# Second natural-layout projection moved ahead of the paired projections, with the gating input spilled to DRAM and each X hi/lo pair held in one tile

A Trainium2 kernel in Tile, reviewed for correctness before it was run.

## The reference

~~~python
import jax, jax.numpy as jnp
from jax import lax
import numpy as np
D_MODEL = 1024
BATCH = 1
SEQ = 1024
DEPTH = 1
CHUNK = 128
PLE_DIM = 256
A_HEADS = 8
A_HEAD_DIM = 64
A_WIDTH = A_HEADS * A_HEAD_DIM
B_GROUPS = 4
B_GROUP_DIM = 128
B_WIDTH = B_GROUPS * B_GROUP_DIM
C_GROUPS = 8
C_GROUP_DIM = 64
C_WIDTH = C_GROUPS * C_GROUP_DIM
CONV_WIDTH = 31
N_BRANCHES = 3
LN_EPS = 1e-5
DEEPNORM_ALPHA = (2 * DEPTH) ** 0.25
DEEPNORM_BETA = (8 * DEPTH) ** -0.25
IN_SIZES = (A_WIDTH, A_WIDTH, A_WIDTH, B_WIDTH, B_WIDTH, C_WIDTH, C_WIDTH, C_WIDTH,
            N_BRANCHES * D_MODEL, D_MODEL)
IN_WIDTH = sum(IN_SIZES)
kernel_name = "hybrid_gmlp_fnet_conformer_deepnorm"
def _standardize(x):
    xf = x.astype(jnp.float32)
    mu = jnp.mean(xf, axis=-1, keepdims=True)
    var = jnp.mean(jnp.square(xf - mu), axis=-1, keepdims=True)
    return ((xf - mu) * lax.rsqrt(var + LN_EPS)).astype(x.dtype)
def _layer_norm(x, g, b):
    return _standardize(x) * g + b
def _spatial_gating(u, v, ln_g, ln_b, w_s, b_s):
    u = jax.nn.gelu(u)
    v = _layer_norm(jax.nn.gelu(v), ln_g, ln_b)
    bsz, seq, _ = v.shape
    n_chunks = seq // CHUNK
    vh = v.reshape(bsz, n_chunks, CHUNK, A_HEADS, A_HEAD_DIM)
    mixed = jnp.einsum('hqk,bnkhd->bnqhd', w_s, vh) + jnp.transpose(b_s)[:, :, None]
    return u * mixed.reshape(bsz, seq, A_WIDTH)
def _fourier_mix(z):
    bsz, seq, _ = z.shape
    zg = z.astype(jnp.float32).reshape(bsz, seq, B_GROUPS, B_GROUP_DIM)
    f = jnp.fft.fftn(zg, axes=(1, 3), norm='ortho')
    return jnp.real(f).reshape(bsz, seq, B_WIDTH).astype(z.dtype)
def _conv_module(val, glu_gate, conv_w, conv_b, ln_g, ln_b):
    h = val * jax.nn.sigmoid(glu_gate)
    h = lax.conv_general_dilated(
        h, conv_w[:, None, :].astype(h.dtype), window_strides=(1,), padding='SAME',
        dimension_numbers=('NWC', 'WIO', 'NWC'),
        feature_group_count=C_WIDTH) + conv_b
    bsz, seq, _ = h.shape
    hg = _standardize(h.reshape(bsz, seq, C_GROUPS, C_GROUP_DIM))
    h = hg.reshape(bsz, seq, C_WIDTH) * ln_g + ln_b
    return jax.nn.silu(h)
def _layer(x, p_i, w_in, b_in, a_ln_g, a_ln_b, a_ws, a_bs, c_conv_w, c_conv_b,
           c_ln_g, c_ln_b, w_pa, w_pb, w_pc, w_out, b_out, w_ple, ln_g, ln_b):
    bsz, seq, _ = x.shape
    proj = x @ w_in + b_in
    split_points = [int(s) for s in np.cumsum(IN_SIZES)[:-1]]
    (a_u, a_v, a_g, b_z, b_g, c_val, c_glu, c_g, merge, ple_g) = jnp.split(
        proj, split_points, axis=-1)
    y_a = _spatial_gating(a_u, a_v, a_ln_g, a_ln_b, a_ws, a_bs) * jax.nn.silu(a_g)
    y_b = _fourier_mix(b_z) * jax.nn.silu(b_g)
    y_c = _conv_module(c_val, c_glu, c_conv_w, c_conv_b, c_ln_g, c_ln_b) * jax.nn.silu(c_g)
    gates = jax.nn.sigmoid(merge).reshape(bsz, seq, N_BRANCHES, D_MODEL)
    merged = (gates[:, :, 0] * (y_a @ w_pa)
              + gates[:, :, 1] * (y_b @ w_pb)
              + gates[:, :, 2] * (y_c @ w_pc))
    mix = merged @ w_out + b_out
    ple = jax.nn.sigmoid(ple_g) * (p_i @ w_ple)
    return _layer_norm(DEEPNORM_ALPHA * x + mix + ple, ln_g, ln_b)
def setup_inputs(seed: int = 0) -> dict:
    key = jax.random.key(seed)
    ks = jax.random.split(key, 24)
    f32 = jnp.float32
    def nrm(k, shape, scale):
        return jax.random.normal(k, shape, f32) * scale
    return {
        "x": nrm(ks[0], (BATCH, SEQ, D_MODEL), 1.0),
        "p": nrm(ks[1], (DEPTH, BATCH, SEQ, PLE_DIM), 1.0),
        "w_in": nrm(ks[2], (DEPTH, D_MODEL, IN_WIDTH), D_MODEL ** -0.5),
        "b_in": nrm(ks[3], (DEPTH, IN_WIDTH), 0.02),
        "a_ln_g": 1.0 + nrm(ks[4], (DEPTH, A_WIDTH), 0.02),
        "a_ln_b": nrm(ks[5], (DEPTH, A_WIDTH), 0.02),
        "a_ws": nrm(ks[6], (DEPTH, A_HEADS, CHUNK, CHUNK), CHUNK ** -0.5),
        "a_bs": 1.0 + nrm(ks[7], (DEPTH, A_HEADS, CHUNK), 0.1),
        "c_conv_w": nrm(ks[8], (DEPTH, CONV_WIDTH, C_WIDTH), CONV_WIDTH ** -0.5),
        "c_conv_b": nrm(ks[9], (DEPTH, C_WIDTH), 0.02),
        "c_ln_g": 1.0 + nrm(ks[10], (DEPTH, C_WIDTH), 0.02),
        "c_ln_b": nrm(ks[11], (DEPTH, C_WIDTH), 0.02),
        "w_pa": nrm(ks[12], (DEPTH, A_WIDTH, D_MODEL), DEEPNORM_BETA * A_WIDTH ** -0.5),
        "w_pb": nrm(ks[13], (DEPTH, B_WIDTH, D_MODEL), DEEPNORM_BETA * B_WIDTH ** -0.5),
        "w_pc": nrm(ks[14], (DEPTH, C_WIDTH, D_MODEL), DEEPNORM_BETA * C_WIDTH ** -0.5),
        "w_out": nrm(ks[15], (DEPTH, D_MODEL, D_MODEL), DEEPNORM_BETA * D_MODEL ** -0.5),
        "b_out": nrm(ks[16], (DEPTH, D_MODEL), 0.02),
        "w_ple": nrm(ks[17], (DEPTH, PLE_DIM, D_MODEL), DEEPNORM_BETA * PLE_DIM ** -0.5),
        "ln_g": 1.0 + nrm(ks[18], (DEPTH, D_MODEL), 0.02),
        "ln_b": nrm(ks[19], (DEPTH, D_MODEL), 0.02),
    }
def reference(x, p, w_in, b_in, a_ln_g, a_ln_b, a_ws, a_bs, c_conv_w, c_conv_b,
              c_ln_g, c_ln_b, w_pa, w_pb, w_pc, w_out, b_out, w_ple, ln_g, ln_b):
    for i in range(DEPTH):
        x = _layer(x, p[i], w_in[i], b_in[i], a_ln_g[i], a_ln_b[i], a_ws[i], a_bs[i],
                   c_conv_w[i], c_conv_b[i], c_ln_g[i], c_ln_b[i], w_pa[i], w_pb[i],
                   w_pc[i], w_out[i], b_out[i], w_ple[i], ln_g[i], ln_b[i])
    return x
_first_inputs = setup_inputs
def setup_inputs(seed=0):
    import zlib
    import numpy as np
    out = dict(_first_inputs(seed))
    spreads = {}
    factors = {'b_in': 8.0,
     'a_ln_g': 8.0,
     'a_ln_b': 8.0,
     'a_bs': 8.0,
     'c_conv_b': 8.0,
     'c_ln_g': 8.0,
     'c_ln_b': 8.0,
     'b_out': 3.543,
     'ln_g': 2.905,
     'ln_b': 2.842}
    for name, (base, spread) in spreads.items():
        noise = np.random.default_rng([zlib.crc32(name.encode()), seed]).standard_normal(out[name].shape)
        drawn = base * np.exp(spread * noise) if base else spread * noise
        out[name] = __import__('jax').numpy.asarray(drawn.astype(out[name].dtype))
    for name, factor in factors.items():
        out[name] = (out[name] * factor).astype(out[name].dtype)
    return out
_narrow_inputs = setup_inputs
def setup_inputs(seed=0):
    out = dict(_narrow_inputs(seed))
    wider = {'a_ln_g': 9.08, 'a_ln_b': 8.39, 'c_ln_g': 7.58, 'c_ln_b': 7.65, 'ln_g': 3.27, 'ln_b': 3.27}
    for name, times in wider.items():
        mean = out[name].mean()
        out[name] = (mean + times * (out[name] - mean)).astype(out[name].dtype)
    return out
_drawn_inputs = setup_inputs
def setup_inputs(seed=0):
    import zlib
    import numpy as np
    out = dict(_drawn_inputs(seed))
    spreads = {}
    factors = {}
    for name, (base, spread) in spreads.items():
        noise = np.random.default_rng([zlib.crc32(name.encode()), seed]).standard_normal(out[name].shape)
        drawn = base * np.exp(spread * noise) if base else spread * noise
        out[name] = __import__('jax').numpy.asarray(drawn.astype(out[name].dtype))
    for name, factor in factors.items():
        out[name] = (out[name] * factor).astype(out[name].dtype)
    return out
~~~

## The kernel before

This version passed the check below.

~~~python
from contextlib import ExitStack
import numpy as np
import concourse.bass as bass
import concourse.tile as tile
from concourse import mybir
from concourse._compat import with_exitstack
F32 = mybir.dt.float32
BF16 = mybir.dt.bfloat16
F32R = mybir.dt.float32r
AF = mybir.ActivationFunctionType
ALU = mybir.AluOpType
P = 128
SEQ = 1024
DM = 1024
KT = DM // P
NPT = SEQ // P
EPS = 1e-5
ALPHA = 2.0 ** 0.25
TAPS = 31
HALF = 512
AHEAD = 300
AHEAD4 = 60
AU, AV, AG, BZ, BG, CV, CGL, CG, MG, PG = 0, 4, 8, 12, 16, 20, 24, 28, 32, 56
C_BIN, C_CW, C_CB, C_LG, C_LB, C_END = 0, 64, 188, 192, 196, 200
R_BZ, R_AV, R_AG, R_AB, R_PG, R_BO, R_LG, R_LB = 0, 512, 1024, 1536, 2048, 3072, 4096, 5120
P1, P2, P3, P4, P5, P6, P7 = range(7)
SIDES = {
    P1: ((0, 0),), P2: ((0, 1),), P4: ((1, 1),), P7: ((0, 0), (1, 0)),
}
@with_exitstack
def hybrid_layer(
    ctx: ExitStack,
    tc: tile.TileContext,
    xT: bass.AP,
    x: bass.AP,
    pT: bass.AP,
    w_in: bass.AP,
    w_p: bass.AP,
    w_out: bass.AP,
    w_ple: bass.AP,
    wsT: bass.AP,
    a_bs: bass.AP,
    colp: bass.AP,
    rowp: bass.AP,
    tabs: bass.AP,
    out: bass.AP,
):
    nc = tc.nc
    const = ctx.enter_context(tc.tile_pool(name="const", bufs=1))
    rawp = ctx.enter_context(tc.tile_pool(name="rawp", bufs=9))
    hip = ctx.enter_context(tc.tile_pool(name="hip", bufs=6))
    lop = ctx.enter_context(tc.tile_pool(name="lop", bufs=6))
    s2 = ctx.enter_context(tc.tile_pool(name="s2", bufs=12))
    st = ctx.enter_context(tc.tile_pool(name="st", bufs=8))
    bigp = ctx.enter_context(tc.tile_pool(name="bigp", bufs=6))
    psp = ctx.enter_context(tc.tile_pool(name="psp", bufs=8, space=bass.MemoryType.PSUM))
    def bank():
        return psp.tile([P, HALF], F32, name="ps", tag="ps")
    def big(shape, dt=F32, name="big"):
        return bigp.tile([P, *shape], dt, name=name, tag="big")
    def tmp(dt=F32, name="t2"):
        return s2.tile([P, HALF], dt, name=name, tag="s2")
    def rawt():
        return rawp.tile([P, HALF], F32, name="raw", tag="raw")
    def split(hi, lo, src):
        nc.scalar.copy(out=hi, in_=src)
        nc.vector.tensor_tensor(out=lo, in0=src, in1=hi.bitcast(F32), op=ALU.subtract)
    def load(src):
        raw = rawt()
        nc.sync.dma_start(out=raw, in_=src)
        return raw
    def split_w(raw):
        hi = hip.tile([P, HALF], F32R, name="hi", tag="hi")
        lo = lop.tile([P, HALF], F32R, name="lo", tag="lo")
        split(hi, lo, raw)
        return hi, lo
    def load_split(src):
        with tc.high_priority(AHEAD):
            return split_w(load(src))
    def row(t, off):
        n = t.shape[-1]
        nc.sync.dma_start(out=t, in_=rowp[0:1, off:off + n].broadcast_to([P, n]))
        return t
    def mm3(ps, s, m, first, last, more=False):
        (sh, sl), (mh, ml) = s, m
        nc.tensor.matmul(ps, lhsT=sh, rhs=mh, start=first, stop=False, skip_group_check=more)
        nc.tensor.matmul(ps, lhsT=sh, rhs=ml, start=False, stop=False, skip_group_check=more)
        nc.tensor.matmul(ps, lhsT=sl, rhs=mh, start=False, stop=last, skip_group_check=more)
    def sub(pair, *idx):
        return tuple(t[idx] for t in pair)
    def add(o, a, b):
        nc.vector.tensor_tensor(out=o, in0=a, in1=b, op=ALU.add)
    def subt(o, a, b):
        nc.vector.tensor_tensor(out=o, in0=a, in1=b, op=ALU.subtract)
    def mul(o, a, b):
        nc.vector.tensor_tensor(out=o, in0=a, in1=b, op=ALU.mult)
    def store(dst, src):
        nc.sync.dma_start(out=dst, in_=src)
    def dram(name, *shape):
        return tc.dram_tile([*shape], F32, name=name)
    d_ple = [[dram(f"d_ple{n}_{h}", P, HALF) for h in range(2)] for n in range(NPT)]
    d_z = [dram(f"d_z{n}", P, HALF) for n in range(NPT)]
    d_mix = dram("d_mix", 4, P, SEQ)
    d_res = [[dram(f"d_res{n}_{h}", P, HALF) for h in range(2)] for n in range(NPT)]
    d_y = {b: [[dram(f"d_y{b}{i}_{h}", P, HALF) for h in range(2)] for i in range(4)] for b in "ac"}
    d_g = {b: [[dram(f"d_g{b}{i}_{h}", P, HALF) for h in range(2)] for i in range(4)] for b in "bc"}
    d_gate = [[[dram(f"d_gate{b}_{d}_{h}", P, HALF) for h in range(2)] for d in range(KT)] for b in range(3)]
    warm = tmp(BF16, "warm")
    nc.vector.memset(warm, 0.0)
    wps = bank()
    for _ in range(8):
        nc.tensor.matmul(wps, lhsT=warm[:, :P], rhs=warm, start=True, stop=True)
    eps_t = const.tile([P, 1], F32, name="eps_t")
    nc.vector.memset(eps_t, EPS)
    mhalf = const.tile([P, 1], F32, name="mhalf")
    nc.vector.memset(mhalf, -0.5)
    cen = const.tile([P, 2, P], F32R, name="cen")
    bsT = const.tile([P, 4, P], F32, name="bsT")
    col = const.tile([P, C_END], F32, name="col")
    part1 = ExitStack()
    xq = part1.enter_context(tc.tile_pool(name="xq", bufs=1))
    def xtile(name):
        return xq.tile([P, HALF], F32R, name=name, tag=name)
    XN = {P1: "b11", P2: "b21", P3: "b22", P4: "t4", P5: "t1", P6: "t2", P7: "t3"}
    X = {p: [(xtile(f"{XN[p]}h{k}"), xtile(f"{XN[p]}l{k}")) for k in range(4)] for p in (P3, P4, P7, P6, P5, P2, P1)}
    pts = [(big([1024], F32R, "ph"), big([1024], F32R, "pl")) for _ in range(2)]
    wpl = {}
    for hf in range(2):
        for k in range(2):
            if hf == 0:
                for i in range(2):
                    cs = slice(i * HALF, (i + 1) * HALF)
                    raw = load(pT[k][:, cs])
                    if i == 0:
                        wraw = load(w_ple[hf][:, k * HALF:(k + 1) * HALF])
                    split(pts[k][0][:, cs], pts[k][1][:, cs], raw)
                    if i == 0:
                        wpl[hf, k] = split_w(wraw)
            else:
                wpl[hf, k] = load_split(w_ple[hf][:, k * HALF:(k + 1) * HALF])
    nc.sync.dma_start(out=col, in_=colp)
    def x_block(k, half, hf):
        return load(xT[half * 4 + k][:, hf * HALF:(hf + 1) * HALF])
    def ple_pass(hf):
        for n in range(NPT):
            b = bank()
            for k in range(2):
                mm3(b, sub(pts[k], slice(None), slice(n * P, (n + 1) * P)), wpl[hf, k], k == 0, k == 1)
            t = tmp(name="zp")
            nc.scalar.copy(out=t, in_=b)
            store(d_ple[n][hf], t)
    def plus(dst, src):
        nc.gpsimd.dma_start(out=dst, in_=src, accum_op=ALU.add)
    def natural_unit(blocks, row1, row2, sink, between=lambda p, k: None):
        bx = [bank() for _ in range(4)]
        by = None
        keep = {}
        chain = {}
        def sides(p):
            with tc.high_priority(AHEAD):
                if p in (P5, P6, P3):
                    if p == P5:
                        for k in range(4):
                            if k % 2 == 0:
                                pair = big([2, HALF], name="a21")
                            chain[k] = pair[:, k % 2]
                            nc.sync.dma_start(out=chain[k], in_=blocks(1, 0, k))
                    j, kh = {P5: (1, 1), P6: (0, 0), P3: (0, 1)}[p]
                    raws = [chain[k] for k in range(4)]
                    for k in range(4):
                        plus(raws[k], blocks(j, kh, k))
                else:
                    srcs = [[blocks(j, kh, k) for j, kh in SIDES[p]] for k in range(4)]
                    raws = [load(s[0]) for s in srcs]
                    for i in range(1, len(SIDES[p])):
                        for k in range(4):
                            plus(raws[k], srcs[k][i])
                return [split_w(r) for r in raws]
        def product(p, banks, first):
            ws = sides(p)
            for k in range(4):
                between(p, k)
                for n in range(4):
                    xs = sub(X[p][k], slice(None), slice(n * P, (n + 1) * P))
                    mm3(banks[n], xs, ws[k], first and k == 0, k == 3, not first)
        def kept(what, rows):
            for n in range(4):
                keep[what, n] = tmp(name=what)
                if rows[1] > 0:
                    add(keep[what, n], bx[n], rows[0])
                else:
                    subt(keep[what, n], bx[n], rows[0])
        product(P1, bx, True)
        kept("p1", (row1, 1))
        by = [bank() for _ in range(4)]
        product(P2, by, True)
        for n in range(4):
            t = keep["p1", n]
            add(t, by[n], t)
            sink(0, n, t)
        bz = [bank() for _ in range(4)]
        product(P5, bz, True)
        product(P6, bx, False)
        kept("u2", (row1, 1))
        product(P7, bx, False)
        kept("u3", (row2, -1))
        for n in range(4):
            t = keep["u3", n]
            add(t, bz[n], t)
            sink(1, n + 4, t)
        product(P4, bx, False)
        for n in range(4):
            t = tmp(name="c21")
            subt(t, bx[n], row2)
            sink(1, n, t)
        product(P3, bz, False)
        for n in range(4):
            t = keep["u2", n]
            add(t, bz[n], t)
            sink(0, n + 4, t)
    def quad_first(k, p, half, hf):
        raw = x_block(k, half, hf)
        split(*X[p][k], raw)
    def quad_rest(k):
        b11, b12 = x_block(k, 0, 0), x_block(k, 0, 1)
        t1 = rawt()
        subt(t1, b11, b12)
        split(*X[P5][k], t1)
        b22 = x_block(k, 1, 1)
        split(*X[P3][k], b22)
        subt(b12, b22, b12)
        split(*X[P7][k], b12)
        t2 = b11
        nc.vector.scalar_tensor_tensor(out=t2, in0=t1, scalar=-1.0, in1=b22, op0=ALU.mult, op1=ALU.subtract)
        split(*X[P6][k], t2)
        b21 = x_block(k, 1, 0)
        t4 = t1
        nc.vector.scalar_tensor_tensor(out=t4, in0=t2, scalar=-1.0, in1=b21, op0=ALU.mult, op1=ALU.subtract)
        split(*X[P4][k], t4)
    ple_pass(0)
    for k in range(4):
        quad_first(k, P1, 0, 0)
    ple_pass(1)
    rows1 = row(big([1024], name="row"), R_BZ)
    rows2 = row(big([1024], name="row"), R_AG)
    wsr = [load(wsT[:, h * HALF:(h + 1) * HALF]) for h in range(2)]
    wsp = (big([1024], F32R, "wsh"), big([1024], F32R, "wsl"))
    for h in range(2):
        split(wsp[0][:, h * HALF:(h + 1) * HALF], wsp[1][:, h * HALF:(h + 1) * HALF], wsr[h])
    for h in range(2):
        nc.sync.dma_start(
            out=bsT[h * 64:(h + 1) * 64],
            in_=a_bs.rearrange("(j two) q -> two j q", two=2)[h:h + 1].broadcast_to([64, 4, P]),
        )
    ctab = [load(tabs[2][:, 512:1024])]
    for i in range(2):
        nc.vector.tensor_copy(out=cen[:, i], in_=ctab[0][:, 256 + i * P:256 + (i + 1) * P])
    def mean_rstd(s):
        mv = st.tile([P, 2], F32, name="mv", tag="mv")
        nc.vector.bn_aggr(out=mv, in_=s.rearrange("p a b -> p (a b)"))
        r = st.tile([P, 1], F32, name="var", tag="var")
        nc.vector.tensor_scalar(r, mv[:, 1:2], EPS, None, op0=ALU.add)
        r2 = st.tile([P, 1], F32, name="rstd", tag="rstd")
        nc.gpsimd.tensor_tensor(out=r2, in0=r, in1=mhalf, op=ALU.pow)
        return mv[:, 0:1], r2
    def affine(v, mu, r, g, b):
        nc.vector.scalar_tensor_tensor(out=v, in0=v, scalar=mu, in1=g, op0=ALU.subtract, op1=ALU.mult)
        nc.vector.scalar_tensor_tensor(out=v, in0=v, scalar=r, in1=b, op0=ALU.mult, op1=ALU.add)
    mixq = []
    ready = []
    def mix_v(n, v):
        vs = tmp(F32R, "vh"), tmp(F32R, "vl")
        split(*vs, v)
        ready.append((n, vs))
        if len(ready) > 1:
            mix_mms(*ready.pop(0))
    def mix_mms(n, vs):
        m = tmp(name="mx").rearrange("p (j q) -> p j q", j=4)
        for jp in range(2):
            b = bank()
            for jj in range(2):
                j = 2 * jp + jj
                mm3(b[:, jj * 256:(jj + 1) * 256], sub(vs, slice(None), slice(j * P, (j + 1) * P)),
                    sub(wsp, slice(None), slice(j * 256, (j + 1) * 256)), True, True)
            bv = b.rearrange("p (j h q) -> p j h q", j=2, h=2)
            for h in range(2):
                ps = slice(h * 64, (h + 1) * 64)
                nc.scalar.copy(out=m[ps, 2 * jp:2 * jp + 2], in_=bv[ps, :, h])
        add(m, m, bsT)
        store(d_mix[:, :, n * P:(n + 1) * P].rearrange("j p q -> p j q"), m)
    def sink_zv(j, n, t):
        if j == 0:
            store(d_z[n], t)
            return
        nc.scalar.activation(out=t, in_=t, func=AF.Gelu_apprx_tanh, scale=-1.0)
        s = st.tile([P, 1, 6], F32, name="bns", tag="bns")
        nc.vector.bn_stats(out=s[:, 0], in_=t)
        mu, r = mean_rstd(s)
        affine(t, mu, r, rows2[:, :HALF], rows2[:, HALF:])
        mixq.append(lambda: mix_v(n, t))
    def between_zv(p, k):
        if p == P1:
            quad_first(k, P2, 1, 0)
        elif p == P2:
            quad_rest(k)
        elif p in (P4, P3) and k > 0 and mixq:
            mixq.pop(0)()
    def blocks_zv(j, kh, k):
        u = (BZ, AV)[j] + 2 * kh + k // 2
        return w_in[u][:, (k % 2) * HALF:(k % 2 + 1) * HALF]
    natural_unit(blocks_zv, rows1[:, :HALF], rows1[:, HALF:], sink_zv, between_zv)
    bgq = []
    def bg():
        if mixq:
            mixq.pop(0)()
        elif ready:
            mix_mms(*ready.pop(0))
        elif bgq:
            bgq.pop(0)()
    class Pair:
        def __init__(self, ct1, ct2, sink1, sink2):
            self.ct, self.sink = (ct1, ct2), (sink1, sink2)
        def block(self, j, kh):
            return w_in[self.ct[j]][:, kh * HALF:(kh + 1) * HALF]
        def side(self, p):
            with tc.high_priority(AHEAD):
                if p == P1:
                    self.a11, self.a12 = load(self.block(0, 0)), load(self.block(0, 1))
                    self.a21, self.a22 = load(self.block(1, 0)), load(self.block(1, 1))
                    return split_w(self.a11)
                if p == P2:
                    return split_w(self.a12)
                if p == P4:
                    return split_w(self.a22)
                if p == P7:
                    plus(self.a11, self.block(1, 0))
                    return split_w(self.a11)
                plus(self.a21, {P5: self.block(1, 1), P6: self.block(0, 0), P3: self.block(0, 1)}[p])
                return split_w(self.a21)
        def product(self, p, b, first):
            wh, wl = self.side(p)
            for k in range(4):
                ks = slice(k * P, (k + 1) * P)
                mm3(b, (wh[:, ks], wl[:, ks]), X[p][k], first and k == 0, k == 3, not first)
            bg()
        def keep(self, name):
            t = tmp(name=name)
            nc.scalar.copy(out=t, in_=self.x)
            return t
        def steps(self, p):
            if p == P1:
                self.x = bank()
                self.product(P1, self.x, True)
                self.p1 = self.keep("p1")
            elif p == P2:
                y = bank()
                self.product(P2, y, True)
                add(self.p1, y, self.p1)
                self.sink[0](0, self.p1)
            elif p == P5:
                self.z = bank()
                self.product(P5, self.z, True)
            elif p == P6:
                self.product(P6, self.x, False)
                self.u2 = self.keep("u2")
            elif p == P7:
                self.product(P7, self.x, False)
                u3 = self.keep("u3")
                add(u3, self.z, u3)
                self.sink[1](1, u3)
            elif p == P4:
                self.product(P4, self.x, False)
                self.sink[1](0, self.x)
            elif p == P3:
                self.product(P3, self.z, False)
                add(self.u2, self.z, self.u2)
                self.sink[0](1, self.u2)
    def act(dst, src, func, ct, sign):
        nc.scalar.activation(out=dst, in_=src, func=func, bias=col[:, ct:ct + 1], scale=sign)
    def in_sbuf(j, hf):
        return (j, hf) != (1, 0)
    def gate_sink(j, ct, func, dst):
        def sink(hf, src):
            t = src if in_sbuf(j, hf) else tmp(name="gate")
            act(t, src, func, ct, -1.0 if j else 1.0)
            store(dst[hf], t)
        return sink
    def two_gates(ct, func, d1, d2):
        return Pair(ct, ct + 1, gate_sink(0, ct, func, d1), gate_sink(1, ct + 1, func, d2))
    def product_pair(ct1, ct2, f2, then):
        got = {}
        def sink1(hf, src):
            got[0, hf] = src
            if (1, hf) in got:
                then(hf, src, got[1, hf])
        def sink2(hf, src):
            t = src if in_sbuf(1, hf) else tmp(name="f2")
            act(t, src, f2, ct2, -1.0)
            got[1, hf] = t
            if (0, hf) in got:
                then(hf, got[0, hf], t)
        return Pair(ct1, ct2, sink1, sink2)
    def a_pair(j):
        def then(hf, u, g):
            act(u, u, AF.Gelu_apprx_tanh, AU + j, 1.0)
            mul(u, u, g)
            m = load(d_mix[j][:, hf * HALF:(hf + 1) * HALF])
            mul(u, u, m)
            store(d_y["a"][j][hf], u)
        return product_pair(AU + j, AG + j, AF.Silu, then)
    acc = [None] * 4
    hc = [None] * 4
    def c_pair(i):
        hc[i] = big([1024], F32, "h")
        def then(hf, v, s):
            nc.vector.scalar_tensor_tensor(
                out=hc[i][:, hf * HALF:(hf + 1) * HALF], in0=v, scalar=col[:, CV + i:CV + i + 1], in1=s,
                op0=ALU.add, op1=ALU.mult)
            done.append(hf)
            if len(done) == 2:
                acc[i] = big([1024], F32, "acc")
                mid = TAPS // 2
                for t in [mid, *(t for t in range(TAPS) if t != mid)]:
                    bgq.append(lambda t=t: tap(i, t))
                for s in finish(i):
                    bgq.append(s)
        done = []
        return product_pair(CV + i, CGL + i, AF.Sigmoid, then)
    def tap(i, t):
        w = col[:, C_CW + i * TAPS + t:C_CW + i * TAPS + t + 1]
        o = t - TAPS // 2
        h = hc[i]
        if o == 0:
            nc.vector.tensor_scalar(acc[i], h, w, col[:, C_CB + i:C_CB + i + 1], op0=ALU.mult, op1=ALU.add)
            return
        a, b = max(0, -o), SEQ - max(0, o)
        nc.vector.scalar_tensor_tensor(
            out=acc[i][:, a:b], in0=h[:, a + o:b + o], scalar=w, in1=acc[i][:, a:b], op0=ALU.mult, op1=ALU.add)
    def finish(i):
        pairs, sq2 = {}, {}
        def half(hf):
            return acc[i][:, hf * HALF:(hf + 1) * HALF]
        def split_c(hf):
            pairs[hf] = tmp(F32R, "ch"), tmp(F32R, "cl")
            split(*pairs[hf], half(hf))
        def center(hf):
            hi, lo = pairs[hf]
            b = bank()
            nc.tensor.matmul(b, lhsT=cen[:, 0], rhs=hi, start=True, stop=False)
            nc.tensor.matmul(b, lhsT=cen[:, 0], rhs=lo, start=False, stop=True)
            nc.scalar.copy(out=half(hf), in_=b)
            sq = tmp(name="sq")
            nc.scalar.activation(out=sq, in_=b, func=AF.Square)
            sq2[hf] = tmp(F32R, "qh"), tmp(F32R, "ql")
            split(*sq2[hf], sq)
        def scale(hf):
            hi, lo = sq2[hf]
            b = bank()
            nc.tensor.matmul(b, lhsT=cen[:, 1], rhs=hi, start=True, stop=False)
            nc.tensor.matmul(b, lhsT=cen[:, 1], rhs=lo, start=False, stop=True)
            sd = tmp(name="sd")
            nc.scalar.activation(out=sd, in_=b, func=AF.Sqrt, bias=eps_t)
            nc.vector.reciprocal(out=sd, in_=sd)
            mul(half(hf), half(hf), sd)
        def swish():
            nc.scalar.activation(out=acc[i], in_=acc[i], func=AF.Silu, scale=col[:, C_LG + i:C_LG + i + 1],
                                 bias=col[:, C_LB + i:C_LB + i + 1])
            for hf in range(2):
                g = load(d_g["c"][i][hf])
                mul(g, half(hf), g)
                store(d_y["c"][i][hf], g)
        return [lambda: split_c(0), lambda: (center(0), split_c(1)), lambda: (center(1), scale(0)),
                lambda: scale(1), swish]
    def bg_gates(b, ct0, i):
        return two_gates(ct0 + 2 * i, AF.Silu, d_g[b][2 * i], d_g[b][2 * i + 1])
    def merge_gates(b, d2):
        ct = MG + b * KT + 2 * d2
        return two_gates(ct, AF.Sigmoid, d_gate[b][2 * d2], d_gate[b][2 * d2 + 1])
    others = [lambda: bg_gates("c", CG, 0), *(lambda j=j: a_pair(j) for j in range(4)), lambda: bg_gates("c", CG, 1),
              *(lambda i=i: bg_gates("b", BG, i) for i in range(2)),
              *(lambda b=b, d2=d2: merge_gates(b, d2) for b in (0, 2, 1) for d2 in range(4))]
    makers = []
    for i in range(4):
        makers += [lambda i=i: c_pair(i), *others[4 * i:4 * i + 4]]
    makers += others[16:]
    def run_pairs(makers):
        prev = None
        for make in [*makers, None]:
            cur = make() if make else None
            for pair, p in ((cur, P1), (prev, P7), (cur, P2), (prev, P4), (prev, P3), (cur, P5), (cur, P6)):
                if pair is not None:
                    pair.steps(p)
            prev = cur
    run_pairs(makers[:20])
    while bgq:
        bgq.pop(0)()
    rowP = row(big([1024], name="row"), R_PG)
    rowO = row(big([1024], name="row"), R_BO)
    def sink_p(j, n, t):
        cs = slice(j * HALF, (j + 1) * HALF)
        nc.scalar.activation(out=t, in_=t, func=AF.Sigmoid, scale=-1.0 if j else 1.0)
        e = load(d_ple[n][j])
        mul(t, t, e)
        r = load(x[n * P:(n + 1) * P, cs])
        nc.vector.scalar_tensor_tensor(out=r, in0=r, scalar=ALPHA, in1=rowO[:, cs], op0=ALU.mult, op1=ALU.add)
        add(t, t, r)
        store(d_res[n][j], t)
    def blocks_p(j, kh, k):
        return w_in[PG + 4 * j + 2 * kh + k // 2][:, (k % 2) * HALF:(k % 2 + 1) * HALF]
    natural_unit(blocks_p, rowP[:, :HALF], rowP[:, HALF:], sink_p)
    run_pairs(makers[20:])
    part1.close()
    s4 = ctx.enter_context(tc.tile_pool(name="s4", bufs=28, reuse_waits="tile"))
    def slot(shape, dt=F32, name="t4"):
        return s4.tile([P, *shape], dt, name=name, tag="s4")
    merged = [None] * KT
    def load_y(halves, ahead, queue):
        pair = slot([1024], F32R, "yh"), slot([1024], F32R, "yl")
        with tc.high_priority(ahead):
            for hf in range(2):
                hs = slice(hf * HALF, (hf + 1) * HALF)
                raw = pair[1][:, hs].bitcast(F32)
                queue.dma_start(out=raw, in_=halves[hf])
                split(pair[0][:, hs], pair[1][:, hs], raw)
        return [sub(pair, slice(None), slice(hf * HALF, (hf + 1) * HALF)) for hf in range(2)]
    def merge_one(branch, y, d, first, step=None):
        ws = load_split(w_p[branch * 4 + d // 2][:, (d % 2) * HALF:(d % 2 + 1) * HALF])
        banks = [bank() for _ in range(2)]
        gate = []
        with tc.high_priority(AHEAD4):
            for hf in range(2):
                gate.append(tmp(name="gate"))
                nc.sync.dma_start(out=gate[hf], in_=d_gate[branch][d][hf])
        for k in range(4):
            ks = slice(k * P, (k + 1) * P)
            for hf in range(2):
                mm3(banks[hf], sub(ws, slice(None), ks), y[k][hf], k == 0, k == 3)
        if first:
            merged[d] = slot([1024], F32, "mg")
        for hf in range(2):
            dst = merged[d][:, hf * HALF:(hf + 1) * HALF]
            if first:
                mul(dst, banks[hf], gate[hf])
            else:
                mul(gate[hf], banks[hf], gate[hf])
                add(dst, dst, gate[hf])
        if step is not None:
            step()
    tab = []
    F = [None] * 4
    AB = [None] * 4
    yB = [None] * 4
    def load_tabs():
        for i in range(3):
            pair = slot([1024], F32R, "tabh"), slot([1024], F32R, "tabl")
            for h in range(2):
                hs = slice(h * HALF, (h + 1) * HALF)
                with tc.high_priority(AHEAD4):
                    raw = load(tabs[i][:, hs])
                split(pair[0][:, hs], pair[1][:, hs], raw)
            tab.append(pair)
    def group(g):
        z = slot([4, 2, P], F32, "z")
        with tc.high_priority(AHEAD4):
            for n in range(NPT):
                nc.sync.dma_start(out=z[:, n // 2, n % 2], in_=d_z[n][:, g * P:(g + 1) * P])
        s = tmp(name="s").rearrange("p (a b c) -> p a b c", a=2, b=2)
        add(s, z[:, 0:2], z[:, 2:4])
        subt(z[:, 0:2], z[:, 0:2], z[:, 2:4])
        add(z[:, 2], s[:, 0], s[:, 1])
        subt(z[:, 3], s[:, 0], s[:, 1])
        F[g] = slot([4, 2, P], F32R, "fh"), slot([4, 2, P], F32R, "fl")
        split(*F[g], z)
    def stage1(g):
        ab = slot([1024], F32R, "abh"), slot([1024], F32R, "abl")
        b1, b02 = bank(), bank()
        for m in range(2):
            for k, lo in ((0, 256), (1, 0)):
                mm3(b1, sub(F[g], slice(None), k, m), sub(tab[m], slice(None), slice(lo, lo + HALF)),
                    m == 0 and k == 0, m == 1 and k == 1)
        for m in range(2):
            mm3(b02[:, :256], sub(F[g], slice(None), 2, m), sub(tab[m], slice(None), slice(768, 1024)), m == 0, m == 1)
        for m in range(2):
            mm3(b02[:, 256:], sub(F[g], slice(None), 3, m), sub(tab[2], slice(None), slice(m * 256, (m + 1) * 256)),
                m == 0, m == 1)
        v = [t.rearrange("p (ab c) -> p ab c", ab=2) for t in ab]
        src1 = b1.rearrange("p (ab c) -> p ab c", ab=2)
        split(v[0][:, :, 0:256], v[1][:, :, 0:256], src1)
        for r in range(2):
            cs = slice(256 + r * P, 256 + (r + 1) * P)
            src = b02[:, r * 256:(r + 1) * 256].rearrange("p (ab c) -> p ab c", ab=2)
            split(v[0][:, :, cs], v[1][:, :, cs], src)
        AB[g] = ab
    def stage2(g):
        cc = sub(tab[2], slice(None), slice(512, 640))
        sc = sub(tab[2], slice(None), slice(640, 768))
        bp, bq, br = bank(), bank(), bank()
        mm3(bp, cc, sub(AB[g], slice(None), slice(0, HALF)), True, True)
        mm3(bq, sc, sub(AB[g], slice(None), slice(HALF, 1024)), True, True)
        mm3(br[:, :2], cc, sub(AB[g], slice(None), slice(768, 770)), True, True)
        q = tmp(name="q")
        nc.scalar.copy(out=q, in_=bq)
        y = slot([1024], F32, "yT")
        yv = y.rearrange("p (q r) -> p r q", r=4)
        subt(yv[:, 1], bp[:, 0:256], q[:, 0:256])
        subt(yv[:, 0:4:2, 0:128], bp[:, 256:512].rearrange("p (r q) -> p r q", r=2),
             q[:, 256:512].rearrange("p (r q) -> p r q", r=2))
        add(yv[:, 3, ::-1], bp[:, 0:256], q[:, 0:256])
        add(yv[:, 2, 255:127:-1], bp[:, 384:512], q[:, 384:512])
        add(yv[:, 0, 255:128:-1], bp[:, 257:384], q[:, 257:384])
        nc.vector.tensor_copy(out=yv[:, 0, 0:1], in_=bp[:, 256:257])
        nc.vector.tensor_copy(out=yv[:, 0, 128:129], in_=br[:, 0:1])
        pair = slot([1024], F32R, "yh"), slot([1024], F32R, "yl")
        for hf in range(2):
            hs = slice(hf * HALF, (hf + 1) * HALF)
            gt = tmp(name="gT")
            nc.sync.dma_start(out=gt, in_=d_g["b"][g][hf])
            mul(y[:, hs], y[:, hs], gt)
            split(pair[0][:, hs], pair[1][:, hs], y[:, hs])
        yB[g] = [sub(pair, slice(None), slice(hf * HALF, (hf + 1) * HALF)) for hf in range(2)]
    yA = [load_y(d_y["a"][j], AHEAD, nc.gpsimd) for j in range(4)]
    steps = [load_tabs, lambda: group(0), lambda: None]
    for g in range(4):
        steps += [lambda g=g: (stage1(g), group(g + 1) if g < 3 else None), lambda: None, lambda g=g: stage2(g)]
    def step():
        if steps:
            steps.pop(0)()
    for d in range(KT):
        merge_one(0, yA, d, True, step if d > 2 else None)
    yC = [load_y(d_y["c"][j], AHEAD, nc.gpsimd) for j in range(4)]
    for d in range(KT):
        merge_one(2, yC, d, False, step)
    while steps:
        step()
    for d in range(KT):
        merge_one(1, yB, d, False)
    mgs = []
    for d in range(KT):
        hi, lo = slot([1024], F32R, "mh"), slot([1024], F32R, "ml")
        split(hi, lo, merged[d])
        mgs.append((hi, lo))
    def out_mms(ps, n, kt, w, cs=slice(0, HALF)):
        mm3(ps[:, cs], sub(mgs[kt], slice(None), slice(n * P, (n + 1) * P)), sub(w, slice(None), cs),
            kt == 0, kt == KT - 1)
    def w_out_block(h, kt):
        return w_out[h * 4 + kt // 2][:, (kt % 2) * HALF:(kt % 2 + 1) * HALF]
    banks = [bank() for _ in range(NPT)]
    for kt in range(KT):
        w = load_split(w_out_block(0, kt))
        for n in range(NPT):
            out_mms(banks[n], n, kt, w)
    wo = []
    for j in range(KT // 2):
        h, l = slot([1024], F32R, "wh"), slot([1024], F32R, "wl")
        for i in range(2):
            hs = slice(i * HALF, (i + 1) * HALF)
            with tc.high_priority(AHEAD4):
                raw = load(w_out_block(1, 2 * j + i))
                split(h[:, hs], l[:, hs], raw)
            wo.append((h[:, hs], l[:, hs]))
    rowLG = row(big([1024], name="row"), R_LG)
    rowLB = row(big([1024], name="row"), R_LB)
    def pieces(n):
        w = HALF // 2 if n == NPT - 1 else HALF
        return [slice(i, i + w) for i in range(0, HALF, w)]
    zs = []
    stats = []
    for n in range(NPT):
        z = big([1024], F32, "zo") if n < 4 else slot([1024], F32, "zo")
        for hf in range(2):
            nc.sync.dma_start(out=z[:, hf * HALF:(hf + 1) * HALF], in_=d_res[n][hf])
        zs.append(z)
        z = z[:, :HALF]
        add(z, banks[n], z)
        cuts = pieces(n)
        stats.append(st.tile([P, 2 * len(cuts), 6], F32, name="bno", tag=f"bno{len(cuts)}",
                             bufs=1 if len(cuts) > 1 else NPT))
        for i, cs in enumerate(cuts):
            nc.vector.bn_stats(out=stats[n][:, i], in_=z[:, cs])
    for n in range(NPT):
        z = zs[n][:, HALF:]
        cuts = pieces(n)
        for i, cs in enumerate(cuts):
            b = bank()
            for kt in range(KT):
                out_mms(b, n, kt, wo[kt], cs)
            add(z[:, cs], b[:, cs], z[:, cs])
            nc.vector.bn_stats(out=stats[n][:, len(cuts) + i], in_=z[:, cs])
        mu, r = mean_rstd(stats[n])
        whole = [slice(0, 1024)] if len(cuts) == 1 else [slice(0, 512), slice(512, 768), slice(768, 1024)]
        for cs in whole:
            affine(zs[n][:, cs], mu, r, rowLG[:, cs], rowLB[:, cs])
            nc.sync.dma_start(out=out[n * P:(n + 1) * P, cs], in_=zs[n][:, cs])
def natural(w):
    h = w.shape[1] // HALF
    return w.reshape(KT // 2, 2, P, h, HALF).transpose(3, 0, 2, 1, 4).reshape(h * KT // 2, P, 1024)
def tables():
    k = np.arange(256)[:, None]
    def cs(p):
        a = 2 * np.pi * ((k * p[None, :]) % SEQ) / SEQ
        return np.cos(a), np.sin(a)
    c1, s1 = cs(4 * np.arange(256) + 1)
    c0, s0 = cs(4 * np.arange(128))
    c2, s2 = cs(4 * np.arange(128) + 2)
    s0[:, 0] = 1.0 - 2.0 * (k[:, 0] % 2)
    c = np.arange(P)
    a = 2 * np.pi * ((c[:, None] * c[None, :]) % P) / P
    norm = 1.0 / np.sqrt(SEQ * P)
    mean = np.kron(np.eye(2), np.full((64, 64), 1.0 / 64))
    t = np.zeros((3, P, 1024))
    for m in range(2):
        r = slice(m * P, (m + 1) * P)
        t[m] = np.concatenate([-s1[r], c1[r], s1[r], c0[r], s0[r]], axis=1)
        t[2, :, m * 256:(m + 1) * 256] = np.concatenate([c2[r], s2[r]], axis=1)
    t[2, :, 512:] = np.concatenate([np.cos(a) * norm, np.sin(a) * norm, np.eye(P) - mean, mean], axis=1)
    return t.astype(np.float32)
def layout(x, p, w_in, b_in, a_ln_g, a_ln_b, a_ws, a_bs, c_conv_w, c_conv_b, c_ln_g, c_ln_b,
           w_pa, w_pb, w_pc, w_out, b_out, w_ple, ln_g, ln_b):
    w = w_in[0]
    units = w.reshape(KT, P, 64, P).transpose(2, 1, 0, 3).reshape(64, P, 1024).copy()
    for ct in (AV, BZ, PG, PG + 4):
        units[ct:ct + 4] = natural(w[:, ct * P:ct * P + HALF])
    w_p = np.stack([a[0].reshape(4, P, 4, 2, P).transpose(2, 1, 3, 0, 4).reshape(4, P, 1024) for a in (w_pa, w_pb, w_pc)])
    b = b_in[0].reshape(64, P)
    colp = np.concatenate([
        b.T,
        c_conv_w[0].reshape(TAPS, 4, P).transpose(2, 1, 0).reshape(P, 4 * TAPS),
        c_conv_b[0].reshape(4, P).T, c_ln_g[0].reshape(4, P).T, c_ln_b[0].reshape(4, P).T,
    ], axis=1)
    rowp = np.concatenate([
        b[BZ:BZ + 4].ravel(), b[AV:AV + 4].ravel(), a_ln_g[0], a_ln_b[0], b[PG:].ravel(), b_out[0], ln_g[0], ln_b[0],
    ])[None]
    return {
        "xT": x[0].T.reshape(KT, P, SEQ),
        "x": x[0],
        "pT": p[0, 0].T.reshape(2, P, SEQ),
        "w_in": units,
        "w_p": w_p.reshape(12, P, 1024),
        "w_out": natural(w_out[0]),
        "w_ple": w_ple[0].reshape(2, P, 2, HALF).transpose(2, 1, 0, 3).reshape(2, P, 1024),
        "wsT": a_ws[0].transpose(2, 0, 1).reshape(P, 1024),
        "a_bs": a_bs[0],
        "colp": colp,
        "rowp": rowp,
        "tabs": tables(),
    }
def kernel(**inputs):
    import concourse.bacc as _bacc
    from concourse.bass_utils import run_bass_kernel_spmd as _run
    nc = _bacc.Bacc("TRN2", target_bir_lowering=False, num_devices=1)
    arrays, args = {}, []
    for name, a in layout(**{k: np.asarray(v) for k, v in inputs.items()}).items():
        a = np.ascontiguousarray(a)
        arrays[f"in_{name}_dram"] = a
        args.append(nc.dram_tensor(f"in_{name}_dram", a.shape, mybir.dt.from_np(a.dtype), kind="ExternalInput").ap())
    args.append(nc.dram_tensor("out_0_dram", (SEQ, DM), F32, kind="ExternalOutput").ap())
    with tile.TileContext(nc) as tc:
        hybrid_layer(tc, *args)
    r = _run(nc, [arrays], core_ids=[0])
    return r.results[0]["out_0_dram"].reshape(1, SEQ, DM)
~~~

## The change

The final-gate projection (`sink_p`) now runs straight after the Z/V projection, so all 24 column pairs form one uninterrupted `run_pairs(makers)` before the merge phase. The normalised V blocks are stored to `d_v` and reloaded by `mix_v`, so they hold no scratch tiles during the two natural units. The spatial mixing then fills the background slots of the first pairs. Each hi/lo pair of X becomes one 4 KiB tile, the same size as an `s4` slot that later reuses the space.

~~~diff
--- before.py
+++ after.py
@@ -99,8 +99,9 @@
     def dram(name, *shape):
         return tc.dram_tile([*shape], F32, name=name)
     d_ple = [[dram(f"d_ple{n}_{h}", P, HALF) for h in range(2)] for n in range(NPT)]
     d_z = [dram(f"d_z{n}", P, HALF) for n in range(NPT)]
+    d_v = [dram(f"d_v{n}", P, HALF) for n in range(NPT)]
     d_mix = dram("d_mix", 4, P, SEQ)
     d_res = [[dram(f"d_res{n}_{h}", P, HALF) for h in range(2)] for n in range(NPT)]
     d_y = {b: [[dram(f"d_y{b}{i}_{h}", P, HALF) for h in range(2)] for i in range(4)] for b in "ac"}
     d_g = {b: [[dram(f"d_g{b}{i}_{h}", P, HALF) for h in range(2)] for i in range(4)] for b in "bc"}
@@ -119,11 +120,12 @@
     col = const.tile([P, C_END], F32, name="col")
     part1 = ExitStack()
     xq = part1.enter_context(tc.tile_pool(name="xq", bufs=1))
     def xtile(name):
-        return xq.tile([P, HALF], F32R, name=name, tag=name)
+        t = xq.tile([P, 2, HALF], F32R, name=name, tag=name)
+        return t[:, 0], t[:, 1]
     XN = {P1: "b11", P2: "b21", P3: "b22", P4: "t4", P5: "t1", P6: "t2", P7: "t3"}
-    X = {p: [(xtile(f"{XN[p]}h{k}"), xtile(f"{XN[p]}l{k}")) for k in range(4)] for p in (P3, P4, P7, P6, P5, P2, P1)}
+    X = {p: [xtile(f"{XN[p]}_{k}") for k in range(4)] for p in (P3, P4, P7, P6, P5, P2, P1)}
     pts = [(big([1024], F32R, "ph"), big([1024], F32R, "pl")) for _ in range(2)]
     wpl = {}
     for hf in range(2):
         for k in range(2):
@@ -267,11 +269,13 @@
         nc.vector.scalar_tensor_tensor(out=v, in0=v, scalar=mu, in1=g, op0=ALU.subtract, op1=ALU.mult)
         nc.vector.scalar_tensor_tensor(out=v, in0=v, scalar=r, in1=b, op0=ALU.mult, op1=ALU.add)
     mixq = []
     ready = []
-    def mix_v(n, v):
+    def mix_v(n):
         vs = tmp(F32R, "vh"), tmp(F32R, "vl")
-        split(*vs, v)
+        with tc.high_priority(AHEAD4):
+            raw = load(d_v[n])
+        split(*vs, raw)
         ready.append((n, vs))
         if len(ready) > 1:
             mix_mms(*ready.pop(0))
     def mix_mms(n, vs):
@@ -296,20 +300,33 @@
         s = st.tile([P, 1, 6], F32, name="bns", tag="bns")
         nc.vector.bn_stats(out=s[:, 0], in_=t)
         mu, r = mean_rstd(s)
         affine(t, mu, r, rows2[:, :HALF], rows2[:, HALF:])
-        mixq.append(lambda: mix_v(n, t))
+        store(d_v[n], t)
+        mixq.append(lambda: mix_v(n))
     def between_zv(p, k):
         if p == P1:
             quad_first(k, P2, 1, 0)
         elif p == P2:
             quad_rest(k)
-        elif p in (P4, P3) and k > 0 and mixq:
-            mixq.pop(0)()
     def blocks_zv(j, kh, k):
         u = (BZ, AV)[j] + 2 * kh + k // 2
         return w_in[u][:, (k % 2) * HALF:(k % 2 + 1) * HALF]
     natural_unit(blocks_zv, rows1[:, :HALF], rows1[:, HALF:], sink_zv, between_zv)
+    rowP = row(big([1024], name="row"), R_PG)
+    rowO = row(big([1024], name="row"), R_BO)
+    def sink_p(j, n, t):
+        cs = slice(j * HALF, (j + 1) * HALF)
+        nc.scalar.activation(out=t, in_=t, func=AF.Sigmoid, scale=-1.0 if j else 1.0)
+        e = load(d_ple[n][j])
+        mul(t, t, e)
+        r = load(x[n * P:(n + 1) * P, cs])
+        nc.vector.scalar_tensor_tensor(out=r, in0=r, scalar=ALPHA, in1=rowO[:, cs], op0=ALU.mult, op1=ALU.add)
+        add(t, t, r)
+        store(d_res[n][j], t)
+    def blocks_p(j, kh, k):
+        return w_in[PG + 4 * j + 2 * kh + k // 2][:, (k % 2) * HALF:(k % 2 + 1) * HALF]
+    natural_unit(blocks_p, rowP[:, :HALF], rowP[:, HALF:], sink_p)
     bgq = []
     def bg():
         if mixq:
             mixq.pop(0)()
@@ -490,26 +507,11 @@
             for pair, p in ((cur, P1), (prev, P7), (cur, P2), (prev, P4), (prev, P3), (cur, P5), (cur, P6)):
                 if pair is not None:
                     pair.steps(p)
             prev = cur
-    run_pairs(makers[:20])
+    run_pairs(makers)
     while bgq:
         bgq.pop(0)()
-    rowP = row(big([1024], name="row"), R_PG)
-    rowO = row(big([1024], name="row"), R_BO)
-    def sink_p(j, n, t):
-        cs = slice(j * HALF, (j + 1) * HALF)
-        nc.scalar.activation(out=t, in_=t, func=AF.Sigmoid, scale=-1.0 if j else 1.0)
-        e = load(d_ple[n][j])
-        mul(t, t, e)
-        r = load(x[n * P:(n + 1) * P, cs])
-        nc.vector.scalar_tensor_tensor(out=r, in0=r, scalar=ALPHA, in1=rowO[:, cs], op0=ALU.mult, op1=ALU.add)
-        add(t, t, r)
-        store(d_res[n][j], t)
-    def blocks_p(j, kh, k):
-        return w_in[PG + 4 * j + 2 * kh + k // 2][:, (k % 2) * HALF:(k % 2 + 1) * HALF]
-    natural_unit(blocks_p, rowP[:, :HALF], rowP[:, HALF:], sink_p)
-    run_pairs(makers[20:])
     part1.close()
     s4 = ctx.enter_context(tc.tile_pool(name="s4", bufs=28, reuse_waits="tile"))
     def slot(shape, dt=F32, name="t4"):
         return s4.tile([P, *shape], dt, name=name, tag="s4")
~~~

## The check

The check is the build for the chip, then a run in the instruction-level simulator with its race detector on. The run must end, and the outputs must be finite and agree with the reference within bounds. The ways it can end:

A. it passes
B. a data race: two accesses to the same memory (SBUF, PSUM or DRAM) that nothing orders, a PSUM bank conflict among them
C. a semaphore race: a wait that different increments can meet, or an increment or clear that is not ordered with a wait and can change what the wait sees
D. deadlock or hang: instructions wait on each other for ever, whether the build finds the cycle, the simulator stops, or the run times out
E. NaN or inf turns up in an output or on the way
F. wrong values: finite, but they differ from the reference by more than the check allows
G. a read of memory that was never written or still holds another tile's data, or an access out of bounds
H. the build refuses the kernel: no space, an operand or instruction that the hardware rules do not allow, or a check of the builder such as low-precision accumulation
I. the chip stops the program with an error

## The review, before the run

**Spatial mixing order.** This is the main new dependency. `sink_zv` now runs `store(d_v[n], t)` and queues `lambda: mix_v(n)`. `n` is a parameter of `sink_zv`, so each closure keeps its own value. All eight entries are queued during the zv unit, and only `bg()` pops them.
- Eight `bg()` calls run `mix_v`. The first leaves one entry in `ready`, and a ninth call flushes the last `mix_mms`.
- `c_pair(0)` alone gives four calls (P1, P2, P5, P6). The next iteration gives P1, P7, P2, P4, P3, so the ninth call falls inside P3 of `c_pair(0)`.
- The taps are appended after that product, so nothing in `bgq` is displaced.
- The first `load(d_mix[j]...)` belongs to `a_pair(0)` at index 2. Its `then` runs in iteration 3, long after every `d_mix` store has been traced.

**DRAM.** `d_v[n]` has one writer and one reader, in that program order, through a tracked DRAM tile as with `d_z`. `tc.high_priority(AHEAD4)` changes priority and does not remove the read-after-write edge. `d_ple` is complete before `sink_p`. `d_res` is read only at the end.

**`big`, 6 slots.** This is the tightest count.
- After zv, `rows1`, `rows2` and both `a21` tiles are dead. `wsh` and `wsl` stay live because mixing has moved later.
- The second unit adds `rowP`, `rowO` and two `a21` tiles: 2 + 4 = 6, an exact fit.
- `h` and `acc` of `c_pair(0)` come after the second unit, when four slots are free again.
- First writes follow code order and the live count in code order never exceeds 6, so no slot cycle forms.

**`raw`, 9 slots.** At P1 a pair holds four, and the previous pair still holds `a11`, `a21` and `a22`, giving seven. One `d_v` load makes eight. The `d_mix` and `d_g` loads come later, one at a time. `sink_p` holds `e` and `r` between products.

**`s2`, 12 slots.** Spilling v lowers the load in the zv unit: four `u2`, four `u3` and one `c21` at a time. In the pairs, mixing needs two vh/vl pairs plus `mx` (5), beside about five pair tiles.

**PSUM, 8 banks.** A natural unit holds `bx` plus `by` or `bz`, which is 8. Mixing no longer asks for a ninth bank in the middle of P4, so this is safer than before. The second unit's `bx` needs the first unit's `c21` subtractions, which depend on nothing later. The pairs hold at most four banks, plus one for background work.

**X tiles.** `[P, 2, HALF]` gives `t[:, 0]` and `t[:, 1]`, disjoint views of 512 contiguous elements. `split` bitcasts the hi view, as other code already does on slices. `sub` indexes the views as 2-D. Total space is unchanged: 28 × 4 KiB against 56 × 2 KiB. Every X reader is traced before `part1.close()`, and `reuse_waits="tile"` makes each `s4` slot wait for the overlapped X tile.

**Seam at pair 20.** `makers[20:]` are gate pairs that write `d_gate` only. `bgq` carries 4 × 36 = 144 entries, and the remaining `bg()` calls or the `while bgq` loop drain it before the pool closes. `swish` of `c_pair(2)` reads `d_g["c"][2]`, written around iteration 8, well before.

**Numerics.** The v round trip is fp32 in and fp32 out. The arithmetic, signs and row offsets of `sink_p` are moved verbatim. The accumulation flags are untouched.

**Least trusted place.** The `big` pool, full at six while `wsp` waits for mixing. Its slot releases depend only on earlier work, so it should schedule.

A 91%, B 2%, C 1%, D 3%, E 0.5%, F 1%, G 0.5%, H 1%, I 0%.

Forecast: A

## The result

The version passed the check. It also gave the right result on a Trainium2 chip.

## An earlier try

An earlier version of this change deadlocked:

~~~text
DeadlockException: Deadlock detected!
Tile row_7600 (needed by I-7601, InstDMACopy from kernel.py::91) is waiting for a slot of tag 'big' of pool 'bigp' (bufs=6); all of that tag's slots are held by a21_4803, a21_4806, acc_4012, row_4595, row_4597, row_7598.
Tile ps_4845 (needed by I-4846, InstMatmult from kernel.py::462) is waiting for a slot of tag 'ps' (without tag= or offset=, a tile's tag is its name) of pool 'psp' (bufs=8); all of that tag's slots are held by ps_4599, ps_4600, ps_4601, ps_4602, ps_4799, ps_4800, ps_4801, ps_4802.
Tile raw_5106 (needed by I-5107, InstDMACopy from kernel.py::71) is waiting for a slot of tag 'raw' (without tag= or offset=, a tile's tag is its name) of pool 'rawp' (bufs=6); all of that tag's slots are held by raw_4940, raw_4944, raw_5086, raw_5089, raw_5096, raw_5099.
Tile hi_5138 (needed by I-5139, InstTensorCopy from kernel.py::67) is waiting for a slot of tag 'hi' (without tag= or offset=, a tile's tag is its name) of pool 'hip' (bufs=6); all of that tag's slots are held by hi_5016, hi_5019, hi_5022, hi_5025, hi_5132, hi_5135.
If the tiles on a line above must be live at the same time, raise bufs= for their tag or give some of them another tag.
[cut]
~~~

From that version to this one:

~~~diff
--- before.py
+++ after.py
@@ -20,7 +20,6 @@
 HALF = 512
 AHEAD = 300
 AHEAD4 = 60
-RAWS, LOS = 6, 9
 AU, AV, AG, BZ, BG, CV, CGL, CG, MG, PG = 0, 4, 8, 12, 16, 20, 24, 28, 32, 56
 C_BIN, C_CW, C_CB, C_LG, C_LB, C_END = 0, 64, 188, 192, 196, 200
 R_BZ, R_AV, R_AG, R_AB, R_PG, R_BO, R_LG, R_LB = 0, 512, 1024, 1536, 2048, 3072, 4096, 5120
@@ -48,9 +47,9 @@
 ):
     nc = tc.nc
     const = ctx.enter_context(tc.tile_pool(name="const", bufs=1))
-    rawp = ctx.enter_context(tc.tile_pool(name="rawp", bufs=RAWS))
+    rawp = ctx.enter_context(tc.tile_pool(name="rawp", bufs=9))
     hip = ctx.enter_context(tc.tile_pool(name="hip", bufs=6))
-    lop = ctx.enter_context(tc.tile_pool(name="lop", bufs=LOS))
+    lop = ctx.enter_context(tc.tile_pool(name="lop", bufs=6))
     s2 = ctx.enter_context(tc.tile_pool(name="s2", bufs=12))
     st = ctx.enter_context(tc.tile_pool(name="st", bufs=8))
     bigp = ctx.enter_context(tc.tile_pool(name="bigp", bufs=6))
@@ -75,17 +74,9 @@
         lo = lop.tile([P, HALF], F32R, name="lo", tag="lo")
         split(hi, lo, raw)
         return hi, lo
-    def load_lo(src):
-        lo = lop.tile([P, HALF], F32R, name="lo", tag="lo")
-        nc.sync.dma_start(out=lo.bitcast(F32), in_=src)
-        return lo
-    def split_lo(lo):
-        hi = hip.tile([P, HALF], F32R, name="hi", tag="hi")
-        split(hi, lo, lo.bitcast(F32))
-        return hi, lo
     def load_split(src):
         with tc.high_priority(AHEAD):
-            return split_lo(load_lo(src))
+            return split_w(load(src))
     def row(t, off):
         n = t.shape[-1]
         nc.sync.dma_start(out=t, in_=rowp[0:1, off:off + n].broadcast_to([P, n]))
@@ -109,6 +100,7 @@
         return tc.dram_tile([*shape], F32, name=name)
     d_ple = [[dram(f"d_ple{n}_{h}", P, HALF) for h in range(2)] for n in range(NPT)]
     d_z = [dram(f"d_z{n}", P, HALF) for n in range(NPT)]
+    d_v = [dram(f"d_v{n}", P, HALF) for n in range(NPT)]
     d_mix = dram("d_mix", 4, P, SEQ)
     d_res = [[dram(f"d_res{n}_{h}", P, HALF) for h in range(2)] for n in range(NPT)]
     d_y = {b: [[dram(f"d_y{b}{i}_{h}", P, HALF) for h in range(2)] for i in range(4)] for b in "ac"}
@@ -129,9 +121,10 @@
     part1 = ExitStack()
     xq = part1.enter_context(tc.tile_pool(name="xq", bufs=1))
     def xtile(name):
-        return xq.tile([P, HALF], F32R, name=name, tag=name)
+        t = xq.tile([P, 2, HALF], F32R, name=name, tag=name)
+        return t[:, 0], t[:, 1]
     XN = {P1: "b11", P2: "b21", P3: "b22", P4: "t4", P5: "t1", P6: "t2", P7: "t3"}
-    X = {p: [(xtile(f"{XN[p]}h{k}"), xtile(f"{XN[p]}l{k}")) for k in range(4)] for p in (P3, P4, P7, P6, P5, P2, P1)}
+    X = {p: [xtile(f"{XN[p]}_{k}") for k in range(4)] for p in (P3, P4, P7, P6, P5, P2, P1)}
     pts = [(big([1024], F32R, "ph"), big([1024], F32R, "pl")) for _ in range(2)]
     wpl = {}
     for hf in range(2):
@@ -141,17 +134,15 @@
                     cs = slice(i * HALF, (i + 1) * HALF)
                     raw = load(pT[k][:, cs])
                     if i == 0:
-                        wraw = load_lo(w_ple[hf][:, k * HALF:(k + 1) * HALF])
+                        wraw = load(w_ple[hf][:, k * HALF:(k + 1) * HALF])
                     split(pts[k][0][:, cs], pts[k][1][:, cs], raw)
                     if i == 0:
-                        wpl[hf, k] = split_lo(wraw)
+                        wpl[hf, k] = split_w(wraw)
             else:
                 wpl[hf, k] = load_split(w_ple[hf][:, k * HALF:(k + 1) * HALF])
     nc.sync.dma_start(out=col, in_=colp)
-    def x_block(k, half, hf, t=None):
-        t = rawt() if t is None else t
-        nc.sync.dma_start(out=t, in_=xT[half * 4 + k][:, hf * HALF:(hf + 1) * HALF])
-        return t
+    def x_block(k, half, hf):
+        return load(xT[half * 4 + k][:, hf * HALF:(hf + 1) * HALF])
     def ple_pass(hf):
         for n in range(NPT):
             b = bank()
@@ -182,11 +173,10 @@
                         plus(raws[k], blocks(j, kh, k))
                 else:
                     srcs = [[blocks(j, kh, k) for j, kh in SIDES[p]] for k in range(4)]
-                    los = [load_lo(s[0]) for s in srcs]
+                    raws = [load(s[0]) for s in srcs]
                     for i in range(1, len(SIDES[p])):
                         for k in range(4):
-                            plus(los[k].bitcast(F32), srcs[k][i])
-                    return [split_lo(lo) for lo in los]
+                            plus(raws[k], srcs[k][i])
                 return [split_w(r) for r in raws]
         def product(p, banks, first):
             ws = sides(p)
@@ -231,20 +221,19 @@
             add(t, bz[n], t)
             sink(0, n + 4, t)
     def quad_first(k, p, half, hf):
-        hi, lo = X[p][k]
-        x_block(k, half, hf, lo.bitcast(F32))
-        split(hi, lo, lo.bitcast(F32))
+        raw = x_block(k, half, hf)
+        split(*X[p][k], raw)
     def quad_rest(k):
         b11, b12 = x_block(k, 0, 0), x_block(k, 0, 1)
         t1 = rawt()
         subt(t1, b11, b12)
         split(*X[P5][k], t1)
-        b22 = x_block(k, 1, 1, X[P3][k][1].bitcast(F32))
+        b22 = x_block(k, 1, 1)
+        split(*X[P3][k], b22)
         subt(b12, b22, b12)
         split(*X[P7][k], b12)
         t2 = b11
         nc.vector.scalar_tensor_tensor(out=t2, in0=t1, scalar=-1.0, in1=b22, op0=ALU.mult, op1=ALU.subtract)
-        split(*X[P3][k], b22)
         split(*X[P6][k], t2)
         b21 = x_block(k, 1, 0)
         t4 = t1
@@ -281,9 +270,11 @@
         nc.vector.scalar_tensor_tensor(out=v, in0=v, scalar=r, in1=b, op0=ALU.mult, op1=ALU.add)
     mixq = []
     ready = []
-    def mix_v(n, v):
+    def mix_v(n):
         vs = tmp(F32R, "vh"), tmp(F32R, "vl")
-        split(*vs, v)
+        with tc.high_priority(AHEAD4):
+            raw = load(d_v[n])
+        split(*vs, raw)
         ready.append((n, vs))
         if len(ready) > 1:
             mix_mms(*ready.pop(0))
@@ -310,18 +301,31 @@
         nc.vector.bn_stats(out=s[:, 0], in_=t)
         mu, r = mean_rstd(s)
         affine(t, mu, r, rows2[:, :HALF], rows2[:, HALF:])
-        mixq.append(lambda: mix_v(n, t))
+        store(d_v[n], t)
+        mixq.append(lambda: mix_v(n))
     def between_zv(p, k):
         if p == P1:
             quad_first(k, P2, 1, 0)
         elif p == P2:
             quad_rest(k)
-        elif p in (P4, P3) and k > 0 and mixq:
-            mixq.pop(0)()
     def blocks_zv(j, kh, k):
         u = (BZ, AV)[j] + 2 * kh + k // 2
         return w_in[u][:, (k % 2) * HALF:(k % 2 + 1) * HALF]
     natural_unit(blocks_zv, rows1[:, :HALF], rows1[:, HALF:], sink_zv, between_zv)
+    rowP = row(big([1024], name="row"), R_PG)
+    rowO = row(big([1024], name="row"), R_BO)
+    def sink_p(j, n, t):
+        cs = slice(j * HALF, (j + 1) * HALF)
+        nc.scalar.activation(out=t, in_=t, func=AF.Sigmoid, scale=-1.0 if j else 1.0)
+        e = load(d_ple[n][j])
+        mul(t, t, e)
+        r = load(x[n * P:(n + 1) * P, cs])
+        nc.vector.scalar_tensor_tensor(out=r, in0=r, scalar=ALPHA, in1=rowO[:, cs], op0=ALU.mult, op1=ALU.add)
+        add(t, t, r)
+        store(d_res[n][j], t)
+    def blocks_p(j, kh, k):
+        return w_in[PG + 4 * j + 2 * kh + k // 2][:, (k % 2) * HALF:(k % 2 + 1) * HALF]
+    natural_unit(blocks_p, rowP[:, :HALF], rowP[:, HALF:], sink_p)
     bgq = []
     def bg():
         if mixq:
@@ -338,13 +342,13 @@
         def side(self, p):
             with tc.high_priority(AHEAD):
                 if p == P1:
-                    self.a11, self.a12 = load(self.block(0, 0)), load_lo(self.block(0, 1))
-                    self.a21, self.a22 = load(self.block(1, 0)), load_lo(self.block(1, 1))
+                    self.a11, self.a12 = load(self.block(0, 0)), load(self.block(0, 1))
+                    self.a21, self.a22 = load(self.block(1, 0)), load(self.block(1, 1))
                     return split_w(self.a11)
                 if p == P2:
-                    return split_lo(self.a12)
+                    return split_w(self.a12)
                 if p == P4:
-                    return split_lo(self.a22)
+                    return split_w(self.a22)
                 if p == P7:
                     plus(self.a11, self.block(1, 0))
                     return split_w(self.a11)
@@ -504,22 +508,7 @@
                 if pair is not None:
                     pair.steps(p)
             prev = cur
-    run_pairs(makers[:20])
-    rowP = row(big([1024], name="row"), R_PG)
-    rowO = row(big([1024], name="row"), R_BO)
-    def sink_p(j, n, t):
-        cs = slice(j * HALF, (j + 1) * HALF)
-        nc.scalar.activation(out=t, in_=t, func=AF.Sigmoid, scale=-1.0 if j else 1.0)
-        e = load(d_ple[n][j])
-        mul(t, t, e)
-        r = load(x[n * P:(n + 1) * P, cs])
-        nc.vector.scalar_tensor_tensor(out=r, in0=r, scalar=ALPHA, in1=rowO[:, cs], op0=ALU.mult, op1=ALU.add)
-        add(t, t, r)
-        store(d_res[n][j], t)
-    def blocks_p(j, kh, k):
-        return w_in[PG + 4 * j + 2 * kh + k // 2][:, (k % 2) * HALF:(k % 2 + 1) * HALF]
-    natural_unit(blocks_p, rowP[:, :HALF], rowP[:, HALF:], sink_p, lambda p, k: bg())
-    run_pairs(makers[20:])
+    run_pairs(makers)
     while bgq:
         bgq.pop(0)()
     part1.close()
~~~

## Which parts matter

Each of these was run through the same check:

- the change without its part at lines 123 to 125 (from `return xq.tile([P, HALF], F32R, name=name, tag=name)`) of the kernel before: passed the check

## Why

**Background work stays out of the second unit.** An earlier try called that unit with `lambda p, k: bg()` and deadlocked.

Its `kernel.py::462` is the first matmul in `center`, found by counting from the diff's `def side` at line 338. That matmul needs `ps_4845`. All eight banks are held by `ps_4599` to `ps_4602` and `ps_4799` to `ps_4802`, which match the unit's `bx` and `bz`.

In code order both groups come before `ps_4845`. `bx` and `bz` give up their banks only at the `c21` subtraction and the final `bz` addition, both later in the code.

Other printed lines show the unit stopped around P7:
- `raw_5086`, `raw_5089`, `raw_5096` and `raw_5099` have the spacing of two `e`/`r` pairs in `sink_p`. `raw_5106` falls where the third `e` would be.
- `raw_4940` and `raw_4944` have the spacing of the two `g` loads in `swish`, which must follow `center`.
- `acc_4012` cannot go before that same background work finishes.
- `row_7600` belongs to `rowLB`, far later in the code. It is only an early load queued behind the jam.

The version that passed calls `natural_unit(blocks_p, rowP[:, :HALF], rowP[:, HALF:], sink_p)` with the default `between`. `bgq = []` is created only afterwards. The unit therefore needs at most eight banks, and no conv `acc` or `h` exists yet.

**V goes through DRAM.** `store(d_v[n], t)` and `raw = load(d_v[n])` are ordered as a write and a read of one tracked DRAM tile.

The small slip would be to keep `t` in `s2` until `mix_v`. Eight V tiles would then be live through the second unit. With four `u2` and four `u3` that makes 16 against `bufs=12`, and the V tiles would be freed only later in the code. By that count it would deadlock; not run.

**The `big` pool fits exactly.** During the second unit it holds `wsh`, `wsl`, `rowP`, `rowO` and two `a21` tiles, six of six.

`rowP` and `rowO` are loaded after the first unit, once `rows1` and `rows2` have had their last use. Loading them before that unit would put them ahead of its `a21` tiles while `rows1`, `rows2`, `wsh` and `wsl` are still live. That would be eight tiles for six slots; not run.

**Mixing finishes before it is read.** Eight `bg()` calls run `mix_v` and a ninth flushes `ready`. Four calls come in the first iteration of `run_pairs`, and the fifth through ninth in the second, ending at P3 of `c_pair(0)`. The first `load(d_mix[j]...)` belongs to `a_pair(0)`, the third maker. All `d_mix` stores are therefore traced first.

**X pairs.** `return t[:, 0], t[:, 1]` gives two disjoint 512-element views, so the operands of `split` and `mm3` are unchanged. The run without this part also passed. Packing is therefore not what makes the version pass the check.

**What the evidence does not settle.** The deadlock message is cut, so any line for `s2` is not shown. The ninth bank alone does not explain the deadlock. The kernel before also asks for a bank in `mix_mms` during P4, when `bx` and `bz` hold eight, and it passed.

The link that kept P7 from running is not pinned down. One candidate is an `s2` tile of the background work that must be written before `u2`. The earlier try also had different `raw` and `lo` counts (6 and 9) and several other differences. No run isolates the `between` argument.

## On a chip

A simulator pass leaves open timing-dependent behaviour on silicon. The accumulating DMAs in `plus` are correct only if each waits for the earlier DMA into the same bytes. This rests on the Trainium skill's page "DMA: Bandwidth & Descriptors", which says that another write landing in between is lost. The reported chip result was right, but one result does not cover every timing.

## The review in hindsight

The forecast was right. The deciding steps were the pool counts: "2 + 4 = 6, an exact fit" for `big`, and "A natural unit holds `bx` plus `by` or `bz`, which is 8" for the banks. The remark that mixing "no longer asks for a ninth bank in the middle of P4" pointed at the resource on which the earlier try shows a waiter.

One gap is real. The review counted eight banks for the second unit without quoting what keeps background work out of it. That is the missing fifth argument of `natural_unit(blocks_p, ...)`, together with `bgq = []` placed after the call. The earlier try, which passed `lambda p, k: bg()` there, stopped inside this unit, though no run isolates that argument.

The review also named `big` as the least trusted place. In the earlier try the `big` line was the first one printed, but its waiter was a much later row load. The bank line's waiter is the earliest in code order of those printed. The nine-call count for mixing and the X-view check both hold.

## What to carry to other kernels

When a phase fills all PSUM banks by itself, check whether any callback inside it can ask for one more bank, and whether the banks it would need are released only later in the code. When work is postponed past such a phase, count every tile that must stay live across it; a round trip through DRAM takes those tiles out of the count. In a deadlock report, put the waiters in code order first: a late row load at the top may only be queued behind the real jam.
